# Transformer block with gated-delta branch, RWKV-like branch and gated FFN

A Trainium2 kernel in Tile, and a series of changes to it. Each change is traced through the code, then its result is given.

The kernel keeps activations transposed, 128 features by 512 tokens, and multiplies by streamed weights with `mm3`, three float32r matmuls over hi/lo splits that accumulate in one PSUM bank. Projections wait in a Python list `queue`; the generator `stream` issues their matmuls, and `fill`, `need` and `drain` interleave them with two recurrences that run over eight 64-token chunks. Large intermediates share the single-buffered tags `slot…` and `slotd…`, short-lived ones the two-slot tags of `tmp`, and gates and branch outputs are parked in DRAM (`asc`, `bsc`, `ysc`, `zsc`). Semaphores follow from tracked tile accesses, while `tc.add_manual_dep` adds scheduling edges for the ScalarE tables and for the placing of some matmuls. Both branches are merged with their gates, and a second normalisation and the gated FFN follow.

## The inputs

The reference program's inputs, by name, type and shape:

~~~text
x: float32 [1, 512, 1024]
c: float32 [1, 1024]
w_ada: float32 [1, 1024, 6144]
b_ada: float32 [1, 6144]
norm1_w: float32 [1, 1024]
w_in: float32 [1, 1024, 5936]
conv_gdn: float32 [1, 4, 1536]
a_log: float32 [1, 8]
dt_bias: float32 [1, 8]
onorm_gdn: float32 [1, 64]
w_branch_gdn: float32 [1, 512, 1024]
mu_rwkv: float32 [1, 1824]
w0: float32 [1, 512]
w2: float32 [1, 64, 512]
a0: float32 [1, 512]
a2: float32 [1, 64, 512]
g2: float32 [1, 160, 512]
k_k: float32 [1, 512]
k_a: float32 [1, 512]
r_k: float32 [1, 8, 64]
lnx_w: float32 [1, 512]
lnx_b: float32 [1, 512]
w_branch_rwkv: float32 [1, 512, 1024]
w_out: float32 [1, 1024, 1024]
norm2_w: float32 [1, 1024]
w_ffn_in: float32 [1, 1024, 5632]
conv_ffn: float32 [1, 3, 2816]
w_ffn_out: float32 [1, 2816, 1024]
norm_f_w: float32 [1024]
~~~

## The kernel

This version passes the check below. Parts that the changes do not touch are left out, as marked.

~~~python
import math
from contextlib import ExitStack
import concourse.bass as bass
import concourse.tile as tile
from concourse import mybir
F32 = mybir.dt.float32
F32R = mybir.dt.float32r
AF = mybir.ActivationFunctionType
ALU = mybir.AluOpType
PSUM = bass.MemoryType.PSUM
DRAM = bass.MemoryType.DRAM
D = 1024
T = 512
KT = 8
DFF = 2816
NF = DFF // 128
C = 64
NC = T // C
EPS = 1e-6
LNX = 64e-5
H = T // 2
COLS = {}
# ... lines 23 to 28 left out
NCOLS = _n
CONS = {}
# ... lines 31 to 35 left out
NCONS = _n
T_LO3, T_GK, T_GQ, T_GV, T_LO1, T_LO2, T_RK, T_RR, T_RV, T_Z, T_GA, T_GB = (
    0, 1, 5, 9, 13, 14, 15, 19, 23, 27, 31, 39)
NT_IN = 47
def body(ctx, tc, io, out, tap=lambda name, ap: None):
    nc = tc.nc
    pe, act, dve, pool, sp = nc.tensor, nc.scalar, nc.vector, nc.gpsimd, nc.sync
    const = ctx.enter_context(tc.tile_pool(name="const", bufs=1))
    sl = ctx.enter_context(tc.tile_pool(name="sl", bufs=1))
    wp = ctx.enter_context(tc.tile_pool(name="wp", bufs=1))
    tp = ctx.enter_context(tc.tile_pool(name="tp", bufs=1))
    hp = ctx.enter_context(tc.tile_pool(name="hp", bufs=1))
    ps = ctx.enter_context(tc.tile_pool(name="ps", bufs=1, space=PSUM))
    dr = ctx.enter_context(tc.tile_pool(name="dr", bufs=1, space=DRAM))
    def slot(i, dtype=F32):
        return sl.tile([128, 2048], dtype, name=f"slot{i}", tag=f"slot{i}")
    def slot2(i, dtype=F32):
        return sl.tile([128, 4096], dtype, name=f"slotd{i}", tag=f"slotd{i}")
    def bank(tag, bufs):
        return ps.tile([128, 512], F32, name=f"ps_{tag}", tag=tag, bufs=bufs)
# ... lines 56 to 62 left out
    def table(name, behind=()):
        i = act.preload_act_table_set(name)
        for o in order["ops"] + ([order["load"]] if order["load"] is not None else []) + list(behind):
            tc.add_manual_dep(i.ins, o.ins.name, after, reason="table order")
        order["load"], order["ops"] = i, []
    def fn(*a, **k):
        i = act.activation(*a, **k)
        tc.add_manual_dep(i.ins, order["load"].ins.name, after, reason="table order")
        order["ops"].append(i)
        return i
    SIG, EXP, SILU = "sigmoid_and_others", "natural_log_exp_and_others", "silu_and_others"
    def tmp(tag, bufs=2):
        return tp.tile([128, 512], F32, name=f"tmp_{tag}", tag=tag, bufs=bufs)
    xs = [slot(10), slot(11)]
    xT = lambda k: xs[k // 4][:, T * (k % 4):T * (k % 4) + T]
    cols = const.tile([128, NCOLS], F32, name="cols")
    cons = const.tile([128, NCONS], F32, name="cons")
    diag = slot2(1)[:, 0:D]
    sc_ = const.tile([128, KT], F32, name="sc")
    cc = const.tile([128, KT], F32, name="cc")
    one = const.tile([128, 128], F32, name="one")
# ... lines 84 to 87 left out
    def col(name, j=0, w=1):
        o = COLS[name][0] + j
        return cols[:, o:o + w]
    def con(name):
        o, w = CONS[name]
        return cons[:, o:o + w]
# ... lines 94 to 96 left out
    kc = const.tile([128, 4], F32, name="kc")
# ... lines 98 to 100 left out
    ones_r = const.tile([128, 128], F32R, name="ones_r")
# ... lines 102 to 107 left out
    def raw_tile():
        return wp.tile([128, 1024], F32, name="raw", tag="raw", bufs=2)
    def split(hi, lo, src, eng=dve, behind=()):
        i = act.copy(hi, src)
        for o in behind:
            tc.add_manual_dep(i.ins, o.ins.name, after, reason="place")
        j = eng.tensor_tensor(lo, src, hi.bitcast(F32), op=ALU.subtract)
        if behind:
            tc.add_manual_dep(j.ins, last["norm"].ins.name, after, reason="place")
    blocks = lambda a: [a[:, 128 * j:128 * j + 128] for j in range(a.shape[-1] // 128)]
    def weights(src, n, spare=None):
        raw = raw_tile()
        sp.dma_start(raw[:, :n], src)
        if spare is not None:
            parts = spare()
            for at, hi, lo in parts:
                split(hi, lo, raw[:, at:at + hi.shape[-1]])
            return [sum((blocks(q[i]) for q in parts), []) for i in (1, 2)]
        hi = wp.tile([128, 1024], F32R, name="whi", tag="whi", bufs=2)
        lo = wp.tile([128, 1024], F32R, name="wlo", tag="wlo", bufs=2)
        split(hi[:, :n], lo[:, :n], raw[:, :n])
        return blocks(hi), blocks(lo)
    def tmp_r(tag):
        return tp.tile([128, 512], F32R, name=f"tmp_{tag}", tag=tag, bufs=2)
    def block_sum(p, src, tag, eng=pool):
        hi, lo = tmp_r(tag), tmp_r("sp")
        split(hi, lo, src, eng)
        pe.matmul(p, ones_r, hi, start=True, stop=False)
        pe.matmul(p, ones_r, lo, start=False, stop=True)
    last = {"step": None, "hold": False, "gate": None, "norm": None}
    def step(*a, **k):
        last["step"] = pe.matmul(*a, **k)
    def mm3(p, w, j, x, start, stop):
        hi, lo = (a[j] for a in w)
        xh, xl = x
        i = pe.matmul(p, hi, xh, start=start, stop=False)
        if last["hold"]:
            tc.add_manual_dep(i.ins, last["step"].ins.name, after, reason="place")
        pe.matmul(p, hi, xl, start=False, stop=False)
        pe.matmul(p, lo, xh, start=False, stop=stop)
        return i
    mod = const.tile([128, 48], F32, name="mod")
    half = const.tile([128, 48], F32, name="half")
    A1 = const.tile([128, 8], F32, name="A1")
    A2 = const.tile([128, 8], F32, name="A2")
    def ada(j, w):
        sp.dma_start(w, io["w_ada"][j])
        i = dve.tensor_tensor_reduce(out=w, in0=w, in1=cond, scale=1.0, scalar=col("b_ada", j), op0=ALU.mult,
                                 op1=ALU.add, accum_out=mod[:, j:j + 1])
        if last["norm"] is not None:
            tc.add_manual_dep(i.ins, last["norm"].ins.name, after, reason="place")
    def ada_half(j, u):
        w = wp.tile([128, T], F32, name="wada", tag="wada")
        part = slice(T * u, T * u + T)
        sp.dma_start(w, io["w_ada"][j][:, part])
        i = dve.tensor_tensor_reduce(out=w, in0=w, in1=cond[:, part], scale=1.0,
                                 scalar=half[:, j:j + 1] if u else col("b_ada", j), op0=ALU.mult, op1=ALU.add,
                                 accum_out=(mod if u else half)[:, j:j + 1])
        if last["gate"] is not None:
            tc.add_manual_dep(i.ins, last["gate"].ins.name, after, reason="place")
            last["gate"] = None
    first_half = []
    ada_rest = [(j, u) for j in range(16, 48) for u in range(2)]
    queue, done = [], set()
    def product(label, src, xs_, evac, psum=mm, late=0, halves=False, spare=None, begin=None, ahead=0):
        n = src.shape[-1] // 128
        pieces = [dict(src=src[:, 128 * k0:128 * min(k0 + 8, n)], k0=k0, n=min(8, n - k0), w=None, spare=spare if k0 == 16 else None)
                  for k0 in range(0, n, 8)]
        return dict(label=label, pieces=pieces, n=n, xs=xs_, evac=evac, psum=psum, late=late, halves=halves, begin=begin, ahead=ahead)
    def stream():
        while queue:
            it = queue.pop(0)
            for nx in [it] + queue[:it["ahead"]]:
                if nx["begin"] is not None:
                    nx["begin"]()
                    nx["begin"] = None
            for _ in range(min(it["late"], len(ada_rest))):
                ada_half(*ada_rest.pop(0))
            for i, q in enumerate(it["pieces"]):
                for a in (it["pieces"][i:] + [b for nx in queue[:2] for b in nx["pieces"]])[:2]:
                    if a["w"] is None:
                        a["w"] = weights(a["src"], a["n"] * 128, a["spare"])
                if it["halves"]:
                    continue
                if i == 0:
                    p = it["psum"]()
                for k in range(q["n"]):
                    at = q["k0"] + k
                    mm3(p, q["w"], k, it["xs"][at], at == 0, at == it["n"] - 1)
                    if at == it["n"] - 1:
                        it["evac"](p)
                        done.add(it["label"])
                    yield
            for u in range(2 if it["halves"] else 0):
                part = slice(H * u, H * u + H)
                p = it["psum"]()[:, 0:H]
                for q in it["pieces"]:
                    for k in range(q["n"]):
                        at = q["k0"] + k
                        mm3(p, q["w"], k, [x[:, part] for x in it["xs"][at]], at == 0, at == it["n"] - 1)
                        yield
                it["evac"](p, u, part)
                done.add(it["label"])
    def insert(items):
        at = 0
        while at < len(queue) and queue[at]["pieces"][0]["w"] is not None:
            at += 1
        queue[at:at] = items
    def prefetch():
        for it in queue[:2]:
            a = it["pieces"][0]
            a["w"] = weights(a["src"], a["n"] * 128)
    gen = [None]
    def fill(n=1):
        for _ in range(n):
            if gen[0] is None:
                if not queue:
                    return
                gen[0] = stream()
            try:
                next(gen[0])
            except StopIteration:
                gen[0] = None
    def need(*labels):
        while not all(l in done for l in labels):
            fill()
    def drain():
        while queue or gen[0] is not None:
            fill()
    def rstd_of(p, scale, dst, bias=eps):
        fn(dst, p, AF.Ln, bias=bias, scale=scale)
        return fn(dst, dst, AF.Exp, scale=-0.5)
    hh = [hp.tile([128, T], F32R, name=f"hh{k}", tag=f"hh{k}") for k in range(KT)]
    hl = [hp.tile([128, T], F32R, name=f"hl{k}", tag=f"hl{k}") for k in range(KT)]
    def norm_h(hi, lo, src, rstd, A, B):
        t = tmp("acc")[:, 0:src.shape[-1]]
        last["norm"] = dve.scalar_tensor_tensor(t, src, A, rstd, op0=ALU.mult, op1=ALU.mult)
        i = act.activation(hi, t, AF.Identity, bias=B)
        dve.scalar_tensor_tensor(lo, t, B, hi.bitcast(F32), op0=ALU.add, op1=ALU.subtract)
        return i
    def first_tiles(src, count, banks, xs_, ready, side, cut=False, behind=()):
        for k in range(KT):
            ready(k)
            raw = raw_tile()
            sp.dma_start(raw[:, :128 * count].rearrange("p (n j) -> p n j", n=count),
                         src[0:count].rearrange("n p j -> p n j")[:, :, k * 128:(k + 1) * 128])
            hi = wp.tile([128, 1024], F32R, name="whi", tag="whi", bufs=2)
            lo = wp.tile([128, 1024], F32R, name="wlo", tag="wlo", bufs=2)
            split(hi[:, :128 * count], lo[:, :128 * count], raw[:, :128 * count], side if k else dve, () if k else behind)
            if k == 0 and cut:
                begun = []
                for part in (slice(0, H), slice(H, T)):
                    for i in range(count):
                        m = mm3(banks[i][:, part], (blocks(hi), blocks(lo)), i, [x[:, part] for x in xs_[0]],
                                part.start == 0, False)
                        begun.append(m)
                        if i + count < len(begun):
                            tc.add_manual_dep(m.ins, begun[i].ins.name, after, reason="first in the bank")
                continue
            for i in range(count):
                mm3(banks[i], (blocks(hi), blocks(lo)), i, xs_[k], k == 0, k == KT - 1)
    cond = const.tile([128, D], F32, name="cond")
# ... lines 270 to 276 left out
    for u in range(2):
        p = pc()
        pe.matmul(p, one, diag[:, T * u:T * u + T], start=True, stop=True)
        act.copy(cond[:, T * u:T * u + T], p)
    total = tmp("rs")
    for k in range(KT):
        sq = total if k == 0 else tmp("sq")
        act.activation(sq, xT(k), AF.Square)
        if k > 0:
            dve.tensor_tensor(total, total, sq, op=ALU.add)
    p = pa()
    pe.matmul(p, one, total, start=True, stop=True)
    rstd = tmp("rs")
    whole = [rstd_of(p, 1.0 / D, rstd)]
    first_ps = [mm(), mm(), pa(), pa(), pc(), pc(), pc()]
    hx = list(zip(hh, hl))
    made = []
    def first_h(k):
        w = slot((2, 3, 8, 9, 12)[k]) if k < 5 else slot2((0, 2, 1)[k - 5])
        ada(8 + k, w[:, 0:D])
        ada(k, w[:, D:2 * D])
        dve.scalar_tensor_tensor(A1[:, k:k + 1], mod[:, 8 + k:9 + k], 1.0, col("norm1", k),
                                 op0=ALU.add, op1=ALU.mult)
        made.append(norm_h(hh[k], hl[k], xT(k), rstd, A1[:, k:k + 1], mod[:, k:k + 1]))
    first_tiles(io["w_in"], 7, first_ps, hx, first_h, pool, behind=whole)
    sp.dma_start(cons, io["cons"])
    def inproj(t, evac, psum=mm, begin=None):
        queue.append(product(t, io["w_in"][t], hx, evac, psum, late=4 if t >= T_GB else 3 if t >= T_GA else 0, begin=begin))
    omu = const.tile([128, 15], F32, name="omu")
    pool.tensor_scalar(omu, cols[:, COLS["mu"][0]:COLS["mu"][0] + 15], -1.0, 1.0, op0=ALU.mult, op1=ALU.add)
    oka = const.tile([128, 4], F32, name="oka")
    pool.tensor_scalar(oka, col("k_a", 0, 4), -1.0, 1.0, op0=ALU.mult, op1=ALU.add)
    def conv(acc, p, w, taps):
        act.activation(acc, p, AF.Copy, scale=w[:, taps - 1:taps])
        for i in range(1, taps):
            dve.scalar_tensor_tensor(acc[:, i:], p[:, :T - i], w[:, taps - 1 - i:taps - i], acc[:, i:],
                                     op0=ALU.mult, op1=ALU.add)
    def token_shift(dst, p, mu, one_mu, n=128):
        act.activation(dst[:n], p[:n], AF.Copy, scale=one_mu[:n])
        dve.scalar_tensor_tensor(dst[:n, 1:], p[:n, :T - 1], mu[:n], dst[:n, 1:], op0=ALU.mult, op1=ALU.add)
    def spill(dst):
        def f(p):
            o = tmp("sp")
            act.copy(o, p)
            sp.dma_start(dst, o)
        return f
    kqs = slot2(0)
    kq = kqs.rearrange("p (a c t) -> p a c t", a=2, c=4)
    gv = ct4(slot(2))
    lora = ct4(slot(11))
    lo1, w2, a2, wt = lora[:, 0], lora[0:65, 1], lora[:, 2], lora[0:65, 3]
    sg2 = const.tile([128, T], F32, name="sg2")
    sg3 = const.tile([32, T], F32, name="sg3")
    sp.dma_start(w2, io["w2"])
    sp.dma_start(a2[64:128], io["a2"])
    pool.memset(wt[64:65], 1.0)
    def gkq(a, j, side=False):
        def f(p):
            acc, w = tmp("sg" if side else "acc"), col("conv_gdn", 4 * (4 * (1 - a) + j), 4)
            if side:
                act.activation(acc, p, AF.Copy, scale=w[:, 3:4])
                for i in range(1, 4):
                    t = tmp("sp")
                    act.activation(t[:, :T - i], p[:, :T - i], AF.Copy, scale=w[:, 3 - i:4 - i])
                    pool.tensor_tensor(acc[:, i:], acc[:, i:], t[:, :T - i], op=ALU.add)
            else:
                conv(acc, p, w, 4)
            fn(kq[:, a, j], acc, AF.Silu)
# ... lines 345 to 368 left out
    beta = const.tile([128, NC, 4], F32, name="beta")
    gl = const.tile([128, NC, 4], F32, name="gl")
# ... lines 371 to 374 left out
    sx = const.tile([128, NC, 4], F32, name="sx")
    s1 = const.tile([128, NC, 4], F32, name="s1")
    s2 = const.tile([128, NC, 4], F32, name="s2")
    s3 = const.tile([128, NC, 4], F32, name="s3")
    nea = const.tile([128, 4], F32, name="nea")
# ... lines 380 to 394 left out
    last["gate"] = dve.scalar_tensor_tensor(gl, s3, -1.0, bc(nea), op0=ALU.mult, op1=ALU.mult)
    def l2norm(dst, scale):
        sq = tmp("sq")
        pool.tensor_tensor(sq, dst, dst, op=ALU.mult)
        q = pa()
        pe.matmul(q, ones_bd, sq, start=True, stop=True)
        rs = tmp("rs")
        rstd_of(q, 1.0, rs)
        dve.scalar_tensor_tensor(dst, dst, scale, rs, op0=ALU.mult, op1=ALU.mult)
# ... lines 404 to 411 left out
    kdec = const.tile([128, NC, 4], F32, name="kdec")
# ... lines 413 to 433 left out
    tap("kq", kq)
    def hs(e):
        return slice(64 * e, 64 * e + 64)
    def heads():
        for ct in range(4):
            for e in range(2):
                yield ct, e, hs(e)
    q4 = lambda a: a.rearrange("p (h k) -> p h k", h=4)
    def quads():
        for e in range(2):
            for b in range(2):
                i0 = (e * 2 + b) * 32
                r0 = 64 * e + 32 * b
                yield e, b, i0, slice(r0, r0 + 32)
    def solve(sv, name, work):
        lsc = dr.tile([128, 32, 32], F32, name=f"lsc_{name}")
        tsc = dr.tile([128, 32, 32], F32, name=f"tsc_{name}")
        usc = dr.tile([128, 32, 32], F32, name=f"usc_{name}")
        for e, b, i0, rows in quads():
            sp.dma_start(lsc[i0:i0 + 32].rearrange("i s t -> s i t"), sv[rows, :, 32 * b:32 * b + 32])
        wk = slot(work).rearrange("p (a t s) -> p a t s", a=2, t=32)
        lt, ti = wk[:, 0], wk[:, 1]
        sp.dma_start(lt, lsc)
        dve.tensor_scalar(ti, lt.rearrange("p s t -> p t s"), -1.0, None, op0=ALU.mult)
        pool.affine_select(out=ti, in_=ti, pattern=[[1, 32], [-1, 32]], base=0, channel_multiplier=0,
                           compare_op=ALU.is_gt, fill=0.0)
        pr = tp.tile([128, 1024], F32, name="pr", tag="pr")
        for j in range(1, 31):
            n = 31 - j
            q = pr[:, :n * j].rearrange("p (t c) -> p t c", c=j)
            dve.tensor_tensor(q, lt[:, j, j + 1:32].unsqueeze(2).broadcast_to([128, n, j]),
                              ti[:, j, 0:j].unsqueeze(1).broadcast_to([128, n, j]), op=ALU.mult)
            dve.tensor_tensor(ti[:, j + 1:32, 0:j], ti[:, j + 1:32, 0:j], q, op=ALU.subtract)
        dve.memset(ti.rearrange("p t s -> p (t s)")[:, ::33], 1.0)
        sp.dma_start(tsc, ti)
        tt = pr.rearrange("p (s t) -> p s t", s=32)
        act.copy(tt, ti.rearrange("p t s -> p s t"))
        sp.dma_start(usc, tt)
        t1 = lt
        for e, b, i0, rows in quads():
            if b == 1:
                pool.memset(sv[rows, :, 0:32], 0.0)
            sp.dma_start(sv[rows, :, 32 * b:32 * b + 32], usc[i0:i0 + 32].rearrange("i s t -> s i t"))
            if b == 0:
                sp.dma_start(t1[rows], tsc[i0:i0 + 32].rearrange("i t s -> t i s"))
        yield
        for h in range(2):
            i_ = slice(16 * h, 16 * h + 16)
            p = pa().rearrange("p (i t) -> p i t", i=16)
            ht = tmp("sg").rearrange("p (i t) -> p i t", i=16)
            for i in range(16):
                for e in range(2):
                    lo_r, hi_r = slice(64 * e, 64 * e + 32), slice(64 * e + 32, 64 * e + 64)
                    pe.matmul(p[hi_r, i, :], sv[lo_r, 16 * h + i, 32:64], t1[lo_r, 16 * h + i, :],
                              start=True, stop=True)
            fill(2)
            for e in range(2):
                hi_r = slice(64 * e + 32, 64 * e + 64)
                act.copy(ht[hi_r], p[hi_r])
            p = pa().rearrange("p (i t) -> p i t", i=16)
            for i in range(16):
                for e in range(2):
                    lo_r, hi_r = slice(64 * e, 64 * e + 32), slice(64 * e + 32, 64 * e + 64)
                    pe.matmul(p[lo_r, i, :], ht[hi_r, i, :], sv[hi_r, 16 * h + i, 32:64],
                              start=True, stop=True)
            fill(2)
            for e in range(2):
                lo_r = slice(64 * e, 64 * e + 32)
                act.mul(sv[lo_r, i_, 32:64], p[lo_r], -1.0)
    def to_natural(src, place, quiet=False):
        for b in range(4):
            p = pa().rearrange("p (h e k) -> p h e k", h=4, e=2)
            for ct in range(4):
                pe.transpose(p[:, ct].rearrange("p e k -> p (e k)"), src[:, ct, 128 * b:128 * b + 128], ident)
            for c in range(2):
                for e in range(2):
                    (act.copy if e == c or quiet else dve.tensor_copy)(place(e, 2 * b + c), p[hs(c), :, e, :])
            fill(1)
    cht = lambda a: a.rearrange("p (c h t) -> p c h t", c=NC, h=4)
    gs = slot2(2)
    ginv = cht(gs[:, 0:2048])
    ke, qe = kq[:, 0], kq[:, 1]
    qs = [qe, ct4(gs[:, 2048:4096])]
    for c in range(NC):
        tc_ = slice(c * C, (c + 1) * C)
        p = pa().rearrange("p (h a t) -> p h a t", h=4, a=2)
        for ct, e, r in heads():
            pe.matmul(p[hs(1 - e), ct], ke[r, ct, tc_], kq[r, :, ct, tc_], start=True, stop=True)
        dve.tensor_tensor(ginv[:, c], p[:, :, 0], ee[:, c], op=ALU.mult)
# ... lines 523 to 526 left out
    egl = const.tile([128, 4, NC], F32, name="egl")
# ... lines 528 to 536 left out
    table(SILU)
    need(T_LO2)
    fn(wt[0:64], lo1[0:64], AF.Tanh)
    for j in range(4):
        fn(gv[:, j], gv[:, j], AF.Silu)
    gvn = slot(8).rearrange("p (c h k) -> p c h k", c=NC, h=4)
    to_natural(gv, lambda e, c: gvn[hs(1 - e), c])
    rv_, rk_ = ct4(slot(2)), ct4(slot(3))
    ar = slot2(1).rearrange("p (a c t) -> p a c t", a=2, c=4)
    rr_ = ar[:, 1]
    zsc = dr.tile([4, 128, T], F32, name="zsc")
    ysc = dr.tile([KT, 128, T], F32, name="ysc")
    asc = dr.tile([KT, 128, T], F32, name="asc")
    bsc = dr.tile([KT, 128, T], F32, name="bsc")
    xsc = dr.tile([KT, 128, T], F32, name="xsc")
    def shift_in(t, dst, m):
        inproj(t, lambda p: token_shift(dst, p, col("mu", m), omu[:, m:m + 1]))
    for j in range(4):
        shift_in(T_RK + j, rk_[:, j], 4 + j)
        shift_in(T_RR + j, rr_[:, j], j)
    for j in range(4):
        shift_in(T_RV + j, rv_[:, j], 8 + j)
    for j in range(4):
        inproj(T_Z + j, spill(zsc[j]))
    sig_in = [False]
    raw_gate, with_y = set(), set()
    fetched = {}
    def fetch(label, tag, src):
        def f():
            fetched[label] = tmp(tag)
            sp.dma_start(fetched[label], src)
        return f
    def gate(n, dst):
        def f(p):
            o = tmp("sp")
            if sig_in[0]:
                fn(o, p, AF.Sigmoid)
            else:
                act.copy(o, p)
                raw_gate.add(n)
            if ("y", n) in fetched:
                dve.tensor_tensor(o, o, fetched.pop(("y", n)), op=ALU.mult)
                with_y.add(n)
            sp.dma_start(dst, o)
        return f
    for n in range(KT):
        inproj(T_GA + n, gate(("a", n), asc[n]),
               begin=lambda n=n: fetch(("y", ("a", n)), "rs", ysc[n])() if ("bg", n) in done else None)
    for n in range(KT - 2):
        inproj(T_GB + n, gate(("b", n), bsc[n]))
    lw = ct4(slot(12))
    fill(2)
    table(SIG)
    fn(sg2, sg2, AF.Sigmoid)
    fn(sg3, sg3, AF.Sigmoid)
    for b in range(4):
        p = pa()
        pe.matmul(p, wt[:, 128 * b:128 * b + 128], w2, start=True, stop=True)
        fn(lw[:, b], p, AF.Sigmoid)
        fill(1)
    for _ in gsolve:
        pass
    need(T_RR + 3)
    aa = ct4(slot(10))
    bonus = ct4(slot(11))
    pend = const.tile([128, 4, NC], F32, name="pend")
    ch = lambda a: a.rearrange("p (c t) -> p c t", c=NC)
    def prepare():
        for ct in range(4):
            p = pa()
            pe.matmul(p, a2[64:128, 128 * ct:128 * ct + 128], lo1[64:128], start=True, stop=True)
            fn(aa[:, ct], p, AF.Sigmoid, bias=col("a0", ct))
            yield
        table(EXP)
# ... lines 611 to 643 left out
    def quarter_tile(tag, bufs=2):
        return q4(tp.tile([128, 256], F32, name=tag, tag=tag, bufs=bufs))
    def more(n):
        next(prep, None)
        fill(n)
    S = None
    last["hold"] = True
    for c in range(NC):
# ... lines 652 to 672 left out
        if c < NC - 1:
# ... lines 674 to 680 left out
            else:
                pool.tensor_tensor(S2, S, egl[:, :, c].unsqueeze(2).broadcast_to([128, 4, C]), op=ALU.mult)
                dve.tensor_tensor(S2, S2, p, op=ALU.add)
        p = q4(pc()[:, 0:256])
        for ct, e, r in heads():
            q = slice(0, 128) if c > 0 else hs(1 - e)
            step(p[r, ct], sv[e][q, ct], qs[e][q, ct, tc_], start=True, stop=True)
        act.copy(qe[:, :, tc_], p)
        if c < NC - 1:
            sv = [quarter_tile("cv") for _ in range(2)]
            for e in range(2):
                act.copy(sv[e][hs(e)], S2[hs(e)])
        S = S2
        more(3)
    last["hold"] = False
    go = qe
    tap("go", go)
    for _ in prep:
        fill(1)
    bh, kh = aa, rk_
    tap("ar", ar)
    tap("bh", bh)
    tap("kh", kh)
    def scores2(left, flip, first, second, n):
        for c in range(NC):
            p = pa().rearrange("p (h a t) -> p h a t", h=4, a=2)
            for ct, e, r in heads():
                pe.matmul(p[hs(1 - e) if flip else r, ct], left[r, ct, c * C:(c + 1) * C],
                          ar[r, :, ct, c * C:(c + 1) * C], start=True, stop=True)
            for a, dst in ((0, first), (1, second)):
                for q in (hs(1), hs(0)) if isinstance(dst, list) else (slice(0, 128),):
                    d = dst[(q.start == 0) == flip][q, c] if isinstance(dst, list) else dst[:, c]
                    act.copy(d, p[q, :, a])
                    if isinstance(dst, list):
                        pool.tensor_tensor(d, d, mask2[q, a].unsqueeze(1).broadcast_to([64, 4, C]), op=ALU.mult)
            fill(n)
    rs_ = slot2(2)
    inv = cht(rs_[:, 0:2048])
    ss = [cht(rs_[:, 2048:4096]), cht(kqs[:, 0:2048])]
    sa_ = [ar[:, 0], ct4(kqs[:, 2048:4096])]
    scores2(bh, False, inv, ss, 0)
    rsolve = solve(rs_[:, 0:2048].rearrange("p (i t) -> p i t", i=32), "r", 12)
    next(rsolve)
    gah, gal = slot(9, F32R), slot(8, F32R)
    ga_h, ga_l = quarter(gah), quarter(gal)
    for ct in range(4):
        sq = tmp("sq")
        act.activation(sq, go[:, ct], AF.Square)
        p = pa()
        pe.matmul(p, ones_bd, sq, start=True, stop=True)
        rs = tmp("rs")
        rstd_of(p, 1.0 / C, rs)
        dve.scalar_tensor_tensor(go[:, ct], go[:, ct], col("onorm"), rs, op0=ALU.mult, op1=ALU.mult)
        fill(1)
    need(T_Z + 3)
    table(SILU)
    for ct in range(4):
        zt, sg = tmp("sg"), tmp("acc")
        sp.dma_start(zt, zsc[ct])
        fn(zt, zt, AF.Silu)
        dve.tensor_tensor(sg, go[:, ct], zt, op=ALU.mult)
        split(ga_h[ct], ga_l[ct], sg)
    table(SIG)
    sig_in[0] = True
    gx = list(zip(ga_h, ga_l))
    insert([product(("bg", n), io["w_bg"][n], gx, spill(ysc[n])) for n in range(KT)])
    sp.dma_start(sa_[1][hs(1)], sa_[0][hs(1)])
    scores2(kh, True, [x.rearrange("p h (c t) -> p c h t", c=NC) for x in sa_], ss, 0)
    need(("bg", KT - 1))
    vs = [cht(slot(8)), cht(slot(9))]
    need(T_RV + 3)
    for ct in range(4):
        pool.tensor_tensor(bonus[:, ct], bonus[:, ct], rv_[:, ct], op=ALU.mult)
    to_natural(rv_, lambda e, c: vs[e][hs(1 - e), c], True)
    kb = [ct4(slot(2)), bh]
    to_natural(bh, lambda e, c: kb[e][hs(e), :, c * C:(c + 1) * C], True)
    to_natural(kh, lambda e, c: kb[e][hs(1 - e), :, c * C:(c + 1) * C], True)
    for _ in rsolve:
        pass
    M = None
    last["hold"] = True
    for c in range(NC):
        tc_ = slice(c * C, (c + 1) * C)
        p = q4(pc()[:, 0:256])
        for ct, e, r in heads():
            q = slice(0, 128) if c > 0 else hs(1 - e)
            step(p[r, ct], sa_[e][q, ct, tc_], vs[e][q, c, ct], start=True, stop=True)
        z = quarter_tile("cz")
        act.copy(z, p)
        fill(3)
        p = q4(pc()[:, 0:256])
        for ct, e, r in heads():
            step(p[r, ct], inv[r, c, ct], z[r, ct], start=True, stop=True)
        act.mul(vs[0][hs(0), c], p[hs(0)], -1.0)
        dve.tensor_scalar(vs[1][hs(1), c], p[hs(1)], -1.0, None, op0=ALU.mult)
        fill(3)
        if c < NC - 1:
# ... lines 778 to 786 left out
            for e in range(2):
                dve.tensor_tensor(vs[e][hs(e), c + 1], t[hs(e)], pl[hs(e)], op=ALU.mult)
            (dve if c == 0 else pool).tensor_tensor(M2, t, pl, op=ALU.mult)
        p = q4(pc()[:, 0:256])
        for ct, e, r in heads():
            step(p[r, ct], vs[e][:, c, ct], ss[e][:, c, ct], start=ct == 0, stop=c == 0 and ct == 3,
                 skip_group_check=True)
        if c > 0:
            for ct, e, r in heads():
                step(p[r, ct], M[r, ct], ar[r, 1, ct, tc_], start=False, stop=ct == 3, skip_group_check=True)
        act.copy(ar[:, 1, :, tc_], p)
        M = M2
        fill(2)
    last["hold"] = False
    ry = ar[:, 1]
    tap("ry", ry)
    g2s = slot2(2)
    g2a, g2b = g2s[:, 0:T], g2s[0:32, T:2 * T]
    sp.dma_start(g2a, io["g2"][0:128])
    sp.dma_start(g2b, io["g2"][128:160])
    table(EXP)
    sig_in[0] = False
    rb_h, rb_l = quarter(slot(2, F32R)), quarter(slot(12, F32R))
    for ct in range(4):
        y = ry[:, ct]
        p = pa()
        block_sum(p, y, "sg")
        t = tmp("acc")
        dve.scalar_tensor_tensor(t, p, -1.0 / C, y, op0=ALU.mult, op1=ALU.add)
        fill(1)
        sq = tmp("sq")
        act.activation(sq, t, AF.Square)
        p = pa()
        block_sum(p, sq, "sg")
        rs = tmp("rs")
        rstd_of(p, 1.0 / C, rs, lnx)
        fill(1)
        dve.scalar_tensor_tensor(t, t, col("lnx_w", ct), rs, op0=ALU.mult, op1=ALU.mult)
        dve.scalar_tensor_tensor(t, t, col("lnx_b", ct), bonus[:, ct], op0=ALU.add, op1=ALU.add)
        p = pa()
        pe.matmul(p, g2a[:, 128 * ct:128 * ct + 128], sg2, start=True, stop=False)
        pe.matmul(p, g2b[:, 128 * ct:128 * ct + 128], sg3, start=False, stop=True)
        dve.tensor_tensor(t, t, p, op=ALU.mult)
        split(rb_h[ct], rb_l[ct], t)
        fill(2)
    need(T_GB + KT - 3)
    table(SIG)
    mh = quarter(slot(8, F32R)) + quarter(slot(10, F32R))
    mls = slot2(0, F32R)
    ml = [mls[:, T * k:T * k + T] for k in range(KT)]
    gates, gate_slot = {}, quarter(slot(11))
    def last_gate(n):
        def f(p):
            gates[n] = gate_slot[len(gates)]
            fn(gates[n], p, AF.Sigmoid)
        return f
    def merge(n):
        def f(p):
            t = tmp("acc")
            if n in gates:
                sb_t = gates[n]
            else:
                sb_t = fetched[("b", n)]
                if ("b", n) in raw_gate:
                    fn(sb_t, sb_t, AF.Sigmoid)
            dve.tensor_tensor(t, sb_t, p, op=ALU.mult)
            sa_t = fetched[("a", n)]
            if ("a", n) in raw_gate:
                fn(sa_t, sa_t, AF.Sigmoid)
            if ("a", n) not in with_y:
                dve.tensor_tensor(sa_t, sa_t, fetched[("y", n)], op=ALU.mult)
            dve.tensor_tensor(t, t, sa_t, op=ALU.add)
            split(mh[n], ml[n], t)
        return f
    def merge_in(n):
        def f():
            fetch(("a", n), "sg", asc[n])()
            if n < KT - 2:
                fetch(("b", n), "sq", bsc[n])()
            if ("a", n) not in with_y:
                fetch(("y", n), "rs", ysc[n])()
        return f
    bx = list(zip(rb_h, rb_l))
    for n in range(KT):
        queue.append(product(("br", n), io["w_br"][n], bx, merge(n), begin=merge_in(n), ahead=1))
        if n in (1, 3):
            g = KT - 2 + n // 2
            queue.append(product(T_GB + g, io["w_in"][T_GB + g], hx, last_gate(g), ahead=1))
    x2s = [slot(9), slot(3)]
    x2 = lambda k: x2s[k // 4][:, T * (k % 4):T * (k % 4) + T]
    for n in range(KT):
        sp.dma_start(x2(n), io["xT"][n])
    sums = [None]
    def residual(n, x, gate, then, total):
        def f(p, u=0, part=slice(0, T)):
            w = part.stop - part.start
            xp = x(n)[:, part]
            dve.scalar_tensor_tensor(xp, p, mod[:, gate + n:gate + n + 1], xp, op0=ALU.mult, op1=ALU.add)
            sq = tmp("sq")[:, 0:w]
            act.activation(sq, xp, AF.Square)
            if n == 0:
                sums[0] = tmp("rs")
                pool.tensor_copy(sums[0], sq)
            elif n < KT - 1:
                pool.tensor_tensor(sums[0], sums[0], sq, op=ALU.add)
            else:
                p = pa()[:, 0:w]
                pe.matmul(p, one, sums[0][:, part], start=True, stop=False)
                pe.matmul(p, one, sq, start=False, stop=True)
                total(p, u, part)
            then(n, xp, u, part)
        return f
    mx = list(zip(mh, ml))
    def keep(n, x, u, part):
        sp.dma_start(xsc[n][:, part], x)
    def total2(p, u, part):
        rstd_of(p, 1.0 / D, rstd2[:, part])
# ... lines 904 to 912 left out
    h2h = [hp.tile([128, T], F32R, name=f"hh{k}", tag=f"hh{k}") for k in range(KT)]
    h2l = [hp.tile([128, T], F32R, name=f"hl{k}", tag=f"hl{k}") for k in range(KT)]
# ... lines 915 to 917 left out
    def second_h(k):
        if k == 2:
            table(SILU, made)
        for part in (slice(0, H), slice(H, T)) if k < 2 else (slice(0, T),):
            made.append(norm_h(h2h[k][:, part], h2l[k][:, part], x2(k)[:, part], rstd2[:, part], A2[:, k:k + 1],
                               mod[:, 24 + k:25 + k]))
# ... lines 924 to 926 left out
    def piece():
        if not pieces:
            f, *a = next(ff)
            t = f(*a)
            pieces.extend(t[:, T * i:T * i + T] for i in range(8 if f is slot2 else 4))
        return pieces.pop(0)
    accs = {}
    def glu_gate(j):
        def f(p):
            accs[j] = acc = tmp("acc")
            conv(acc, p, col("conv_ffn", 3 * j, 3), 3)
            fn(acc, acc, AF.Silu)
        return f
    def glu_up(j):
        def f(p):
            t = tmp("sg")
            dve.tensor_tensor(t, accs[j], p, op=ALU.mult)
            fh.append(piece())
            fl.append(piece())
            split(fh[j], fl[j], t)
        return f
# ... lines 948 to 953 left out
    hx3 = [hp.tile([128, T], F32, name=f"x3_{k}", tag=f"hh{k}") for k in range(KT)]
# ... lines 955 to 962 left out
    def scaled(n, x, u, part):
        act.activation(xn[n][:, part], x, AF.Copy, scale=col("normf", n))
        if n == KT - 1:
            for m in range(KT):
                eng = pool if m in (3, 5, 7) else dve
                eng.tensor_tensor(xn[m][:, part], xn[m][:, part], rstd3[:, part], op=ALU.mult)
                if m % 2:
                    v = ct4(xns[m // 4])[:, m % 4 - 1:m % 4 + 1, part]
                    sp.dma_start(out[m - 1:m + 1].rearrange("n p t -> p n t")[:, :, part], v)
    def total3(p, u, part):
        rstd_of(p, 1.0 / D, rstd3[:, part])
    def spare():
        hi, lo = ([hp.tile([128, T], F32R, name=f"sp{k}", tag=f"hl{k}") for k in ks] for ks in ((0, 1), (2, 3)))
        return [(0, hi[0], lo[0]), (T, hi[1][:, 0:H], lo[1][:, 0:H])]
# ... lines 977 to 980 left out
def _arrays(inputs):
# ... lines 982 to 1020 left out
    le = np.tile((s64[:, None] <= s64[None, :]).astype(np.float32), (2, 1))
    lt = np.tile((s64[:, None] < s64[None, :]).astype(np.float32), (2, 1))
# ... lines 1023 to 1036 left out
def build(shapes, tap_fn=None):
    import concourse.bacc as bacc
    nc = bacc.Bacc("TRN2", target_bir_lowering=False, num_devices=1)
    io = {n: nc.dram_tensor(f"in_{n}", s, F32, kind="ExternalInput").ap() for n, s in shapes.items()}
    out = nc.dram_tensor("out_yT", (8, 128, T), F32, kind="ExternalOutput").ap()
    with tile.TileContext(nc) as tc, ExitStack() as ctx:
        if tap_fn is None:
            body(ctx, tc, io, out)
        else:
            body(ctx, tc, io, out, lambda name, ap: tap_fn(nc, name, ap))
    return nc
def kernel(**inputs):
    import numpy as np
    from concourse.bass_utils import run_bass_kernel_spmd
    arrays = {n: np.ascontiguousarray(a) for n, a in _arrays(inputs).items()}
    nc = build({n: a.shape for n, a in arrays.items()})
    r = run_bass_kernel_spmd(nc, [{f"in_{n}": a for n, a in arrays.items()}], core_ids=[0])
    y = r.results[0]["out_yT"]
    return np.ascontiguousarray(y.reshape(D, T).T)[None]
~~~

## The check

Each version is built for the chip and then run in the instruction-level simulator with its race detector on. The run must end, and the outputs must be finite and agree with the reference within bounds. A version can fail by a data race (a PSUM bank conflict among them), a semaphore race, a deadlock, NaN or inf, wrong values, a read of memory that it has not written, or a refusal by the build. The simulator fills memory that was never written with NaN and refuses most reads of bytes that still belong to an earlier tile. Tile gives a tile its slot at its first write; tiles of one tag take their slots in the order in which the code first writes them, while other ready work may be reordered; a deadlock over slots is found when the kernel is built.

## Change 1, to the kernel above

This one passes the check and is taken as given; a later change starts from it.

~~~diff
--- before.py
+++ after.py
@@ -169,18 +169,14 @@
     first_half = []
     ada_rest = [(j, u) for j in range(16, 48) for u in range(2)]
     queue, done = [], set()
-    def product(label, src, xs_, evac, psum=mm, late=0, halves=False, spare=None, begin=None, ahead=0):
+    def product(label, src, xs_, evac, psum=mm, late=0, halves=False, spare=None):
         n = src.shape[-1] // 128
         pieces = [dict(src=src[:, 128 * k0:128 * min(k0 + 8, n)], k0=k0, n=min(8, n - k0), w=None, spare=spare if k0 == 16 else None)
                   for k0 in range(0, n, 8)]
-        return dict(label=label, pieces=pieces, n=n, xs=xs_, evac=evac, psum=psum, late=late, halves=halves, begin=begin, ahead=ahead)
+        return dict(label=label, pieces=pieces, n=n, xs=xs_, evac=evac, psum=psum, late=late, halves=halves)
     def stream():
         while queue:
             it = queue.pop(0)
-            for nx in [it] + queue[:it["ahead"]]:
-                if nx["begin"] is not None:
-                    nx["begin"]()
-                    nx["begin"] = None
             for _ in range(min(it["late"], len(ada_rest))):
                 ada_half(*ada_rest.pop(0))
             for i, q in enumerate(it["pieces"]):
@@ -300,8 +296,8 @@
         made.append(norm_h(hh[k], hl[k], xT(k), rstd, A1[:, k:k + 1], mod[:, k:k + 1]))
     first_tiles(io["w_in"], 7, first_ps, hx, first_h, pool, behind=whole)
     sp.dma_start(cons, io["cons"])
-    def inproj(t, evac, psum=mm, begin=None):
-        queue.append(product(t, io["w_in"][t], hx, evac, psum, late=4 if t >= T_GB else 3 if t >= T_GA else 0, begin=begin))
+    def inproj(t, evac, psum=mm):
+        queue.append(product(t, io["w_in"][t], hx, evac, psum, late=2 if t >= T_GB else 2 if t >= T_GA else 0 if t >= T_Z else 0))
     omu = const.tile([128, 15], F32, name="omu")
     pool.tensor_scalar(omu, cols[:, COLS["mu"][0]:COLS["mu"][0] + 15], -1.0, 1.0, op0=ALU.mult, op1=ALU.add)
     oka = const.tile([128, 4], F32, name="oka")
@@ -558,32 +554,10 @@
         shift_in(T_RV + j, rv_[:, j], 8 + j)
     for j in range(4):
         inproj(T_Z + j, spill(zsc[j]))
-    sig_in = [False]
-    raw_gate, with_y = set(), set()
-    fetched = {}
-    def fetch(label, tag, src):
-        def f():
-            fetched[label] = tmp(tag)
-            sp.dma_start(fetched[label], src)
-        return f
-    def gate(n, dst):
-        def f(p):
-            o = tmp("sp")
-            if sig_in[0]:
-                fn(o, p, AF.Sigmoid)
-            else:
-                act.copy(o, p)
-                raw_gate.add(n)
-            if ("y", n) in fetched:
-                dve.tensor_tensor(o, o, fetched.pop(("y", n)), op=ALU.mult)
-                with_y.add(n)
-            sp.dma_start(dst, o)
-        return f
     for n in range(KT):
-        inproj(T_GA + n, gate(("a", n), asc[n]),
-               begin=lambda n=n: fetch(("y", ("a", n)), "rs", ysc[n])() if ("bg", n) in done else None)
-    for n in range(KT - 2):
-        inproj(T_GB + n, gate(("b", n), bsc[n]))
+        inproj(T_GA + n, spill(asc[n]))
+    for n in range(KT):
+        inproj(T_GB + n, spill(bsc[n]))
     lw = ct4(slot(12))
     fill(2)
     table(SIG)
@@ -740,8 +714,6 @@
         fn(zt, zt, AF.Silu)
         dve.tensor_tensor(sg, go[:, ct], zt, op=ALU.mult)
         split(ga_h[ct], ga_l[ct], sg)
-    table(SIG)
-    sig_in[0] = True
     gx = list(zip(ga_h, ga_l))
     insert([product(("bg", n), io["w_bg"][n], gx, spill(ysc[n])) for n in range(KT)])
     sp.dma_start(sa_[1][hs(1)], sa_[0][hs(1)])
@@ -805,7 +777,6 @@
     sp.dma_start(g2a, io["g2"][0:128])
     sp.dma_start(g2b, io["g2"][128:160])
     table(EXP)
-    sig_in[0] = False
     rb_h, rb_l = quarter(slot(2, F32R)), quarter(slot(12, F32R))
     for ct in range(4):
         y = ry[:, ct]
@@ -829,49 +800,26 @@
         dve.tensor_tensor(t, t, p, op=ALU.mult)
         split(rb_h[ct], rb_l[ct], t)
         fill(2)
-    need(T_GB + KT - 3)
+    drain()
     table(SIG)
-    mh = quarter(slot(8, F32R)) + quarter(slot(10, F32R))
-    mls = slot2(0, F32R)
-    ml = [mls[:, T * k:T * k + T] for k in range(KT)]
-    gates, gate_slot = {}, quarter(slot(11))
-    def last_gate(n):
-        def f(p):
-            gates[n] = gate_slot[len(gates)]
-            fn(gates[n], p, AF.Sigmoid)
-        return f
+    mh = [hp.tile([128, T], F32R, name=f"hh{k}", tag=f"hh{k}") for k in range(KT)]
+    ml = [hp.tile([128, T], F32R, name=f"hl{k}", tag=f"hl{k}") for k in range(KT)]
     def merge(n):
         def f(p):
-            t = tmp("acc")
-            if n in gates:
-                sb_t = gates[n]
-            else:
-                sb_t = fetched[("b", n)]
-                if ("b", n) in raw_gate:
-                    fn(sb_t, sb_t, AF.Sigmoid)
+            t, sa_t, sb_t, ya_t = tmp("acc"), tmp("sg"), tmp("sq"), tmp("rs")
+            sp.dma_start(sa_t, asc[n])
+            sp.dma_start(sb_t, bsc[n])
+            sp.dma_start(ya_t, ysc[n])
+            fn(sa_t, sa_t, AF.Sigmoid)
+            fn(sb_t, sb_t, AF.Sigmoid)
+            pool.tensor_tensor(ya_t, sa_t, ya_t, op=ALU.mult)
             dve.tensor_tensor(t, sb_t, p, op=ALU.mult)
-            sa_t = fetched[("a", n)]
-            if ("a", n) in raw_gate:
-                fn(sa_t, sa_t, AF.Sigmoid)
-            if ("a", n) not in with_y:
-                dve.tensor_tensor(sa_t, sa_t, fetched[("y", n)], op=ALU.mult)
-            dve.tensor_tensor(t, t, sa_t, op=ALU.add)
+            dve.tensor_tensor(t, t, ya_t, op=ALU.add)
             split(mh[n], ml[n], t)
-        return f
-    def merge_in(n):
-        def f():
-            fetch(("a", n), "sg", asc[n])()
-            if n < KT - 2:
-                fetch(("b", n), "sq", bsc[n])()
-            if ("a", n) not in with_y:
-                fetch(("y", n), "rs", ysc[n])()
         return f
     bx = list(zip(rb_h, rb_l))
     for n in range(KT):
-        queue.append(product(("br", n), io["w_br"][n], bx, merge(n), begin=merge_in(n), ahead=1))
-        if n in (1, 3):
-            g = KT - 2 + n // 2
-            queue.append(product(T_GB + g, io["w_in"][T_GB + g], hx, last_gate(g), ahead=1))
+        queue.append(product(("br", n), io["w_br"][n], bx, merge(n), late=2))
     x2s = [slot(9), slot(3)]
     x2 = lambda k: x2s[k // 4][:, T * (k % 4):T * (k % 4) + T]
     for n in range(KT):
~~~

## Change 2, to the kernel above

~~~diff
--- before.py
+++ after.py
@@ -740,14 +740,10 @@
         fn(zt, zt, AF.Silu)
         dve.tensor_tensor(sg, go[:, ct], zt, op=ALU.mult)
         split(ga_h[ct], ga_l[ct], sg)
-    table(SIG)
-    sig_in[0] = True
     gx = list(zip(ga_h, ga_l))
     insert([product(("bg", n), io["w_bg"][n], gx, spill(ysc[n])) for n in range(KT)])
-    sp.dma_start(sa_[1][hs(1)], sa_[0][hs(1)])
-    scores2(kh, True, [x.rearrange("p h (c t) -> p c h t", c=NC) for x in sa_], ss, 0)
     need(("bg", KT - 1))
-    vs = [cht(slot(8)), cht(slot(9))]
+    vs = [cht(slot(8)), cht(kqs[:, 2048:4096])]
     need(T_RV + 3)
     for ct in range(4):
         pool.tensor_tensor(bonus[:, ct], bonus[:, ct], rv_[:, ct], op=ALU.mult)
~~~

The change removes the sigmoid table switch, the copy into `sa_[1]` and the `scores2(kh, ...)` call, and moves `vs[1]` from slot 9 into `kqs[:, 2048:4096]`. Two things are to be checked: whether `ss` and `sa_` are fully written with both score sets before the chunk loop reads them, and whether `vs[1]` and `sa_[1]` never need the same bytes of `kqs` at once.

The one remaining call is `scores2(bh, False, inv, ss, 0)`. `inv` is no list and gets all 128 partitions. For `ss`, `dst[(q.start == 0) == flip]` with `flip` false sends `hs(1)` to `ss[1]` and `hs(0)` to `ss[0]`. Partitions 64 to 127 of `ss[0]` belonged to the removed `kh` call. `ss[0]` is `rs_[:, 2048:4096]`, tag `slotd2`, so its upper half is never written by this tile, and the bytes still belong to the earlier tile `gs`. At c = 0 and e = 0, `step(p[r, ct], vs[e][:, c, ct], ss[e][:, c, ct], ...)` reads all 128 partitions and is refused.

`vs[1]` and `sa_[1]` both cover `kqs[:, 2048:4096]`. `to_natural(rv_, ...)` writes `vs[1][hs(0)]`, and the loop's first `step` reads those bytes as `sa_[1]`. This is a second fault, but one of values: the bytes are written and belong to the live tile `kqs`, so that read proceeds. Values are compared only after the run, and the refusal at `ss[0]` ends it in trip 0.

Verdict: it reads memory that it has not written, or goes out of bounds.

Result: the version read memory that it had not written, or went out of bounds.

~~~text
RuntimeError: Attempt to read data for sbuf tensor slotd2_2351 (id: 277) accessed memory that's potentially conflicting with
  - slotd2_830 (line 53, 
~~~

## Change 3, on top of change 1

~~~diff
--- before.py
+++ after.py
@@ -473,6 +473,7 @@
             if b == 0:
                 sp.dma_start(t1[rows], tsc[i0:i0 + 32].rearrange("i t s -> t i s"))
         yield
+        held, last["hold"] = last["hold"], True
         for h in range(2):
             i_ = slice(16 * h, 16 * h + 16)
             p = pa().rearrange("p (i t) -> p i t", i=16)
@@ -480,7 +481,7 @@
             for i in range(16):
                 for e in range(2):
                     lo_r, hi_r = slice(64 * e, 64 * e + 32), slice(64 * e + 32, 64 * e + 64)
-                    pe.matmul(p[hi_r, i, :], sv[lo_r, 16 * h + i, 32:64], t1[lo_r, 16 * h + i, :],
+                    step(p[hi_r, i, :], sv[lo_r, 16 * h + i, 32:64], t1[lo_r, 16 * h + i, :],
                               start=True, stop=True)
             fill(2)
             for e in range(2):
@@ -490,7 +491,7 @@
             for i in range(16):
                 for e in range(2):
                     lo_r, hi_r = slice(64 * e, 64 * e + 32), slice(64 * e + 32, 64 * e + 64)
-                    pe.matmul(p[lo_r, i, :], ht[hi_r, i, :], sv[hi_r, 16 * h + i, 32:64],
+                    step(p[lo_r, i, :], ht[hi_r, i, :], sv[hi_r, 16 * h + i, 32:64],
                               start=True, stop=True)
             fill(2)
             for e in range(2):
@@ -675,28 +676,29 @@
     tap("ar", ar)
     tap("bh", bh)
     tap("kh", kh)
-    def scores2(left, flip, first, second, n):
-        for c in range(NC):
-            p = pa().rearrange("p (h a t) -> p h a t", h=4, a=2)
-            for ct, e, r in heads():
-                pe.matmul(p[hs(1 - e) if flip else r, ct], left[r, ct, c * C:(c + 1) * C],
-                          ar[r, :, ct, c * C:(c + 1) * C], start=True, stop=True)
-            for a, dst in ((0, first), (1, second)):
-                for q in (hs(1), hs(0)) if isinstance(dst, list) else (slice(0, 128),):
-                    d = dst[(q.start == 0) == flip][q, c] if isinstance(dst, list) else dst[:, c]
-                    act.copy(d, p[q, :, a])
-                    if isinstance(dst, list):
-                        pool.tensor_tensor(d, d, mask2[q, a].unsqueeze(1).broadcast_to([64, 4, C]), op=ALU.mult)
-            fill(n)
     rs_ = slot2(2)
     inv = cht(rs_[:, 0:2048])
     ss = [cht(rs_[:, 2048:4096]), cht(kqs[:, 0:2048])]
-    sa_ = [ar[:, 0], ct4(kqs[:, 2048:4096])]
-    scores2(bh, False, inv, ss, 0)
+    sa_ = [ar[:, 0], ct4(slot(9))]
+    sp.dma_start(sa_[1][hs(1)], sa_[0][hs(1)])
+    for c in range(NC):
+        tc_ = slice(c * C, (c + 1) * C)
+        both = [f().rearrange("p (h a t) -> p h a t", h=4, a=2) for f in (pa, pc)]
+        for ct, e, r in heads():
+            for left, q in ((bh, r), (kh, hs(1 - e))):
+                pe.matmul(both[e][q, ct], left[r, ct, tc_], ar[r, :, ct, tc_], start=True, stop=True)
+        for e in range(2):
+            p, q = both[e], hs(1 - e)
+            (dve.tensor_copy if e and c % 2 else act.copy)(inv[hs(e), c], p[hs(e), :, 0])
+            dve.tensor_tensor(ss[e][:, c], p[:, :, 1], mask2[:, 1].unsqueeze(1).broadcast_to([128, 4, C]), op=ALU.mult)
+            act.copy(sa_[e][q, :, tc_], p[q, :, 0])
+    for e in range(2):
+        d = sa_[e][hs(1 - e)].rearrange("p h (c t) -> p h c t", c=NC)
+        pool.affine_select(out=d, in_=d, pattern=[[0, 4], [0, NC], [1, C]], base=0, channel_multiplier=-1,
+                           compare_op=ALU.is_gt, fill=0.0)
     rsolve = solve(rs_[:, 0:2048].rearrange("p (i t) -> p i t", i=32), "r", 12)
     next(rsolve)
-    gah, gal = slot(9, F32R), slot(8, F32R)
-    ga_h, ga_l = quarter(gah), quarter(gal)
+    ga_h = quarter(slot(8, F32R))
     for ct in range(4):
         sq = tmp("sq")
         act.activation(sq, go[:, ct], AF.Square)
@@ -708,18 +710,17 @@
         fill(1)
     need(T_Z + 3)
     table(SILU)
+    ga_l = [tmp_r(tag) for tag in ("acc", "acc", "sq", "sq")]
     for ct in range(4):
-        zt, sg = tmp("sg"), tmp("acc")
+        zt, sg = tmp("sg"), tmp("rs")
         sp.dma_start(zt, zsc[ct])
         fn(zt, zt, AF.Silu)
         dve.tensor_tensor(sg, go[:, ct], zt, op=ALU.mult)
         split(ga_h[ct], ga_l[ct], sg)
     gx = list(zip(ga_h, ga_l))
     insert([product(("bg", n), io["w_bg"][n], gx, spill(ysc[n])) for n in range(KT)])
-    sp.dma_start(sa_[1][hs(1)], sa_[0][hs(1)])
-    scores2(kh, True, [x.rearrange("p h (c t) -> p c h t", c=NC) for x in sa_], ss, 0)
     need(("bg", KT - 1))
-    vs = [cht(slot(8)), cht(slot(9))]
+    vs = [cht(slot(8)), cht(kqs[:, 2048:4096])]
     need(T_RV + 3)
     for ct in range(4):
         pool.tensor_tensor(bonus[:, ct], bonus[:, ct], rv_[:, ct], op=ALU.mult)
~~~

The change computes both score sets in one loop, moves `sa_[1]`, `ga_h`, `ga_l` and `vs[1]` to other buffers, and turns on `last["hold"]` within `solve`. Two things are to be checked: whether the four `ga_l` tiles can hold every `acc` and `sq` slot until the `bg` products finish, and whether `sa_[0][hs(1)]` is overwritten only after its old values are read.

Tags `acc` and `sq` have two slots each, and `ga_l` takes all four. `split(ga_h[ct], ga_l[ct], sg)` writes them beside temporaries of tags `sg` and `rs`; the `bg` matmuls read them last, traced when `need(("bg", KT - 1))` returns. In between, `stream` evacuates only gate and `bg` products, because `need(T_Z + 3)` has finished everything queued ahead of the gates. Both kinds use `spill`, whose tag is `sp`. The next printed `tmp("acc")` and `tmp("sq")` stand in the loop that fills `rb_h`, so no fifth slot is asked for.

`sp.dma_start(sa_[1][hs(1)], sa_[0][hs(1)])` saves the old half before the loop. In trip c, 16 matmuls reading `ar[r, :, ct, tc_]` precede `act.copy(sa_[e][q, :, tc_], p[q, :, 0])`. The copy touches only the 64 columns of chunk c, later trips read other columns, and tracked write-after-read dependencies hold it behind the DMA and those matmuls. In `solve`, 32 `step` calls precede the first `fill(2)`, so `mm3` finds an earlier matmul. `held` is not read back, so the flag stays on until the line after the next chunk loop clears it.

Verdict: it passes the check.

Result: the version passed the check.

## Change 4, to the kernel above

~~~diff
--- before.py
+++ after.py
@@ -566,7 +566,7 @@
             fetched[label] = tmp(tag)
             sp.dma_start(fetched[label], src)
         return f
-    def gate(n, dst):
+    def gate(n, dst, with_y=None):
         def f(p):
             o = tmp("sp")
             if sig_in[0]:
@@ -574,9 +574,9 @@
             else:
                 act.copy(o, p)
                 raw_gate.add(n)
-            if ("y", n) in fetched:
-                dve.tensor_tensor(o, o, fetched.pop(("y", n)), op=ALU.mult)
-                with_y.add(n)
+            if with_y is not None:
+                y = fetched.pop(("y", with_y))
+                dve.tensor_tensor(o, o, y, op=ALU.mult)
             sp.dma_start(dst, o)
         return f
     for n in range(KT):
~~~

The change gives `gate` a parameter `with_y`, default `None`, which shadows the outer set and decides whether the gate is multiplied by a fetched `y`. Two things are to be checked: whether each `asc[n]` is multiplied by `ysc[n]` exactly once across `gate` and `merge`, and whether the `rs` tiles fetched by `begin` give up their slots when `gate` does not read them.

Both calls, `gate(("a", n), asc[n])` and `gate(("b", n), bsc[n])`, leave the parameter at `None`, so `gate` stores a sigmoid or, with `raw_gate.add(n)`, the raw value. No line adds to the outer `with_y`, which `merge` and `merge_in` still read, so `("a", n) not in with_y` holds for all eight n. `merge_in` fetches `ysc[n]` under `("y", n)`. `merge` applies the sigmoid where the gate is raw and then runs `dve.tensor_tensor(sa_t, sa_t, fetched[("y", n)], op=ALU.mult)`: one multiplication per n.

`begin` can still load `ysc[n]` into an `rs` tile under `("y", ("a", n))`. Its only accessor is that DMA. A release depends on a tile's accessors and not on the dictionary entry, so the slot returns when the DMA has finished. In the merge, `ahead=1` begins the current and the next item, and `merge(n)` is traced before the next item is popped. At most two `("y", n)` tiles are therefore live, which two `rs` slots hold.

Verdict: it passes the check.

Result: the version passed the check.

## Change 5, on top of change 4

~~~diff
--- before.py
+++ after.py
@@ -169,15 +169,15 @@
     first_half = []
     ada_rest = [(j, u) for j in range(16, 48) for u in range(2)]
     queue, done = [], set()
-    def product(label, src, xs_, evac, psum=mm, late=0, halves=False, spare=None, begin=None, ahead=0):
+    def product(label, src, xs_, evac, psum=mm, late=0, halves=False, spare=None, begin=None):
         n = src.shape[-1] // 128
         pieces = [dict(src=src[:, 128 * k0:128 * min(k0 + 8, n)], k0=k0, n=min(8, n - k0), w=None, spare=spare if k0 == 16 else None)
                   for k0 in range(0, n, 8)]
-        return dict(label=label, pieces=pieces, n=n, xs=xs_, evac=evac, psum=psum, late=late, halves=halves, begin=begin, ahead=ahead)
+        return dict(label=label, pieces=pieces, n=n, xs=xs_, evac=evac, psum=psum, late=late, halves=halves, begin=begin)
     def stream():
         while queue:
             it = queue.pop(0)
-            for nx in [it] + queue[:it["ahead"]]:
+            for nx in [it] + queue[:1]:
                 if nx["begin"] is not None:
                     nx["begin"]()
                     nx["begin"] = None
@@ -559,7 +559,7 @@
     for j in range(4):
         inproj(T_Z + j, spill(zsc[j]))
     sig_in = [False]
-    raw_gate, with_y = set(), set()
+    raw_gate = set()
     fetched = {}
     def fetch(label, tag, src):
         def f():
@@ -834,10 +834,10 @@
     mh = quarter(slot(8, F32R)) + quarter(slot(10, F32R))
     mls = slot2(0, F32R)
     ml = [mls[:, T * k:T * k + T] for k in range(KT)]
-    gates, gate_slot = {}, quarter(slot(11))
+    gates = {}
     def last_gate(n):
         def f(p):
-            gates[n] = gate_slot[len(gates)]
+            gates[n] = tmp("sq")
             fn(gates[n], p, AF.Sigmoid)
         return f
     def merge(n):
@@ -850,12 +850,7 @@
                 if ("b", n) in raw_gate:
                     fn(sb_t, sb_t, AF.Sigmoid)
             dve.tensor_tensor(t, sb_t, p, op=ALU.mult)
-            sa_t = fetched[("a", n)]
-            if ("a", n) in raw_gate:
-                fn(sa_t, sa_t, AF.Sigmoid)
-            if ("a", n) not in with_y:
-                dve.tensor_tensor(sa_t, sa_t, fetched[("y", n)], op=ALU.mult)
-            dve.tensor_tensor(t, t, sa_t, op=ALU.add)
+            dve.tensor_tensor(t, t, fetched[("a", n)], op=ALU.add)
             split(mh[n], ml[n], t)
         return f
     def merge_in(n):
@@ -863,15 +858,13 @@
             fetch(("a", n), "sg", asc[n])()
             if n < KT - 2:
                 fetch(("b", n), "sq", bsc[n])()
-            if ("a", n) not in with_y:
-                fetch(("y", n), "rs", ysc[n])()
         return f
     bx = list(zip(rb_h, rb_l))
     for n in range(KT):
-        queue.append(product(("br", n), io["w_br"][n], bx, merge(n), begin=merge_in(n), ahead=1))
+        queue.append(product(("br", n), io["w_br"][n], bx, merge(n), begin=merge_in(n)))
         if n in (1, 3):
             g = KT - 2 + n // 2
-            queue.append(product(T_GB + g, io["w_in"][T_GB + g], hx, last_gate(g), ahead=1))
+            queue.append(product(T_GB + g, io["w_in"][T_GB + g], hx, last_gate(g)))
     x2s = [slot(9), slot(3)]
     x2 = lambda k: x2s[k // 4][:, T * (k % 4):T * (k % 4) + T]
     for n in range(KT):
~~~

The change makes `stream` run `begin` one item ahead for every product, reduces the `asc` part of `merge` to adding the fetched tile, and puts `gates` in `sq` tiles. Two things are to be checked: whether every `asc[n]` already holds the sigmoid gate times `ysc[n]` when `merge` adds it, and whether the two `sq` slots suffice for both `gates` tiles and the `bsc` fetches.

Each `gate` call leaves its parameter at `None`, so `asc[n]` is a gate without `ysc[n]`, raw where `sig_in[0]` was false. `merge` now adds `fetched[("a", n)]` bare, which drops the product. That fault would show only in values, and the slots are met earlier, while the kernel is built.

Tag `sq` has two slots. The product behind br 1 writes `gates[6]`, which lives until `merge(6)`. Popping the product behind br 3 begins br 4, fetching `bsc[4]`; its evacuation then writes `gates[7]`. `merge(4)` frees the `bsc[4]` tile and `gates[7]` takes that slot. Popping br 4 begins br 5, whose `bsc[5]` fetch needs a third slot.

The fetch waits for `merge(6)` to read `gates[6]`. `merge(6)` first writes its `acc` tile `t`, and tiles of one tag are first written in code order, so it stands behind the `t` of `merge(5)`. That one is written by `dve.tensor_tensor(t, sb_t, p, op=ALU.mult)`, with `sb_t` the missing `bsc[5]`. `merge(7)`, which would free `gates[7]`, stands further back, so the circle is closed.

Verdict: it deadlocks.

Result: the version deadlocked.

~~~text
DeadlockException: Deadlock detected!
Tile tmp_sq_4660 (needed by I-4661, InstDMACopy from kernel.py::567) is waiting for a slot of tag 'sq' of pool 'tp' (bufs=2); all of that tag's slots are held by tmp_sq_4566, tmp_sq_4656.
Tile tmp_sg_4714 (needed by I-4715, InstDMACopy from kernel.py::567) is waiting for a slot of tag 'sg' of pool 'tp' (bufs=2); all of that tag's slots are held by tmp_sg_4658, tmp_sg_4687.
Tile ps_mm_4746 (needed by I-4747, InstMatmult from kernel.py::143) is waiting for a slot of tag 'mm' of pool 'ps' (bufs=2); all of that tag's slots are held by ps_mm_4695, ps_mm_4722.
Tile whi_4772 (needed by I-4774, InstTensorCopy from kernel.py::111) is waiting for a slot of tag 'whi' (without tag= or offset=, a tile's tag is its name) of pool 'wp' (bufs=2); all of that tag's slots are held by whi_4718, whi_4742.
[cut]
~~~
